# A change to a kernel

A Trainium2 kernel in raw Bass. Each change is traced through the code before it is run; then its result is given, and at the end why.

## The inputs

From the reference program:

~~~python
D_MODEL = 1024
BATCH = 1
SEQ = 512
DEPTH = 1
PLE_DIM = 256
M_HEADS = 4
M_HEAD_DIM = 128
M_WIDTH = M_HEADS * M_HEAD_DIM
M_CHUNK = 64
A_HEADS = 8
A_KV_GROUPS = 2
A_HEAD_DIM = 64
A_WIDTH = A_HEADS * A_HEAD_DIM
KV_WIDTH = A_KV_GROUPS * A_HEAD_DIM
CMP_BLOCK = 32
CMP_STRIDE = 16
CMP_HIDDEN = 128
SEL_BLOCK = 64
N_SELECT = 16
WINDOW = 512
A_Q_BLOCK = 32
ALIBI_MAX = 8.0
MIX_WIDTH = M_WIDTH + A_WIDTH
IN_WIDTH = 4 * M_WIDTH + 2 * M_HEADS + A_WIDTH + 6 * KV_WIDTH + 3 * A_HEADS
D_FF = 2048
CONV_WIDTH = 3
EPS = 1e-6
NEG = -1e30
BIG = 1e30
DEPTH_2 = 2
GRID_W = 64
N_META = 16
HEAD_DIM = 64
ATTN_HEADS = 8
ATTN_KV_HEADS = 2
ATTN_GROUP = ATTN_HEADS // ATTN_KV_HEADS
ATTN_WIDTH = ATTN_HEADS * HEAD_DIM
ATTN_KV_WIDTH = ATTN_KV_HEADS * HEAD_DIM
NA_HEADS = 8
NA_WIDTH = NA_HEADS * HEAD_DIM
NA_KH_MAX = 8
NA_KW = 16
Q_BLOCK = 128
ROPE_THETA = 10000.0
IN_COLS = ATTN_WIDTH * 2 + ATTN_KV_WIDTH * 2 + NA_WIDTH * 4 + D_MODEL * 2
_drawn_inputs = setup_inputs
def setup_inputs(seed=0):
    out = dict(first_inputs(seed))
    for name, value in second_inputs(seed + 1).items():
        if name != "x":
            out[name + "_2"] = value
    return out
def setup_inputs(seed=0):
    import zlib
    import numpy as np
    out = dict(_drawn_inputs(seed))
    spreads = {}
    factors = {'mlstm_norm_g': 3.014,
     'cmp_pos_k': 8.0,
     'cmp_pos_v': 8.0,
     'conv_b': 6.287,
     'ple_norm_g': 7.346,
     'norm_g_2': 6.982,
     'q_norm_g_2': 8.0,
     'k_norm_g_2': 8.0,
     'na_rpb_2': 8.0}
    for name, (base, spread) in spreads.items():
        noise = np.random.default_rng([zlib.crc32(name.encode()), seed]).standard_normal(out[name].shape)
        drawn = base * np.exp(spread * noise) if base else spread * noise
        out[name] = __import__('jax').numpy.asarray(drawn.astype(out[name].dtype))
    for name, factor in factors.items():
        out[name] = (out[name] * factor).astype(out[name].dtype)
    return out
~~~

## The kernel

This version passes the check below. Parts that the changes do not touch are left out, as marked.

~~~python
import math
from contextlib import ExitStack
import concourse.bass as bass
import numpy as np
from concourse import mybir
F32, F32R, BF16 = mybir.dt.float32, mybir.dt.float32r, mybir.dt.bfloat16
ALU, ACT, AX = mybir.AluOpType, mybir.ActivationFunctionType, mybir.AxisListType
P = 128
S, D = 512, 1024
KT, TT = D // P, S // P
EPS, NEG = 1e-6, -1e30
PLE, FF = 256, 2048
MH, MD = 4, 128
AH, AG, AD = 8, 2, 64
NH = 8
CB, CS, CH = 32, 16, 128
NC = (S - CB) // CS + 1
MW, AW, KW = MH * MD, AH * AD, AG * AD
Z_MQ, Z_MK, Z_MV, Z_MO = 0, MW, 2 * MW, 3 * MW
Z_MI = 4 * MW
Z_AQ = Z_MI + 2 * MH
Z_KC = Z_AQ + AW
Z_VC, Z_KS, Z_VS, Z_KX, Z_VX = (Z_KC + i * KW for i in range(1, 6))
Z_AG = Z_KC + 6 * KW
FOUR_ROWS = 4 * 4 * S
META = 16
T2 = S + META
HALF = T2 // 2
ROW = 576
GW, ROWS = 64, S // 64
NAW = 16
QB = P // ROWS
C_QA, C_KA, C_VA, C_ZA = 0, 512, 640, 768
# ... lines 34 to 39 stand in the diff
    dist = (S - P) + q[:, None] - np.arange(S)[None, :]
    out["ndist"] = np.where(dist >= 0, -dist, NEG)
    head = (q[:, None] // AD) * (AH // AG) + np.arange(AH // AG)[None, :]
    out["qscale"] = AD ** -0.5 * 2.0 ** (head + 1.0)
    out["later"] = np.where(q[None, :] >= q[:, None], 0.0, NEG)
    t = (np.arange(TT)[None, :] * P + q[:, None])[:, :, None, None]
    end = np.arange(32)[None, None, None, :] * CS + CB - 1
    slope = (2.0 ** -(np.arange(AH) + 1.0))[None, None, :, None]
    ok = (end <= t) & (np.arange(32) < NC)
    out["cbias"] = np.where(ok, -slope * (t - end), NEG) + 0 * slope
    out["cvalid"] = (ok + 0 * end)[:, :, 0, :]
    out["hsel"] = (q[:, None] // AD == np.arange(2)[None, :])
    blk = q[:, None] // META
    out["own_pair"] = (blk % 2 * 4 + blk // 2 == np.arange(AH)[None, :])
    out["own_head"] = (blk == np.arange(AH)[None, :])
    out["spread"] = ((q[:, None] % 64 == q[None, :] % META) & (q[:, None] % 64 < META))
    inv = (np.float32(10000.0) ** (-np.arange(0, 32, 2, dtype=np.float32) / np.float32(32))).astype(np.float32)
    n = np.arange(S)
    row = np.concatenate([n % ROWS, np.zeros(META, int)]).astype(np.float32)
    col = np.concatenate([n // ROWS, np.zeros(META, int)]).astype(np.float32)
    ang = np.concatenate([row[None] * inv[:, None]] * 2 + [col[None] * inv[:, None]] * 2)
    out["cos"] = np.tile(np.cos(ang), (2, 1))
    out["sin"] = np.tile(np.sin(ang), (2, 1)) * np.where(q[:, None] % 32 < 16, -1.0, 1.0)
    cc, jj = (q // ROWS)[:, None], (np.arange(2 * P) // ROWS)[None, :]
    for name, b in (("na_first", 0), ("na_inner", 1), ("na_last", GW // QB - 1)):
        c, j = QB * b + cc, QB * b - 8 + jj
        start = np.clip(c - NAW // 2, 0, GW - NAW)
        out[name] = np.where((j >= start) & (j < start + NAW), 0.0, NEG)
    sel = np.zeros((P, MH, P))
    for h in range(MH):
        sel[h, h] = 1.0
    out["pick"] = sel
    return {k: np.asarray(v, np.float32).reshape(P, -1) for k, v in out.items()}
PARAMS = [("ln1", 8), ("ln2", 8), ("ple", 8), ("fin1", 8), ("conv_w", 48), ("conv_b", 16), ("mnorm", 4),
          ("pe_k", 32), ("pe_v", 32), ("gate_b", 2), ("norm_a", 8), ("norm_b", 8), ("fin2", 8),
          ("qg_a", 1), ("qg_b", 1), ("kg_a", 1), ("kg_b", 1)]
def offsets(pairs):
    at, out = 0, {}
    for name, n in pairs:
        out[name] = (at, n)
        at += n
    return out, at
class Tally:
    def step(self, *operands, **options):
        return self
    matmul = transpose = activation = dma_start = then_inc = wait_ge = memset = step
    tensor_tensor = tensor_scalar = scalar_tensor_tensor = tensor_copy = reciprocal = step
    stream_shuffle = reduce_max = reduce_sum = tensor_tensor_scan = tensor_tensor_reduce = step
# ... lines 88 to 93 left out
    def wait_ge(self, sem, value):
        if self.passed.get(sem.name, 0) < value:
            self.e.wait_ge(sem, value)
            self.passed[sem.name] = value
# ... lines 98 to 113 left out
    def at(self, *event):
        return self.sem, self.value[event] if self.counted else self.value.get(event, self.step)
# ... lines 116 to 120 left out
    def at(self, *event):
        for s in self.signals:
            if s.has(*event):
                return s.at(*event)
        assert not self.signals[0].counted, event
        return self.signals[0].at(*event)
# ... lines 127 to 141 left out
def program(nc, A):
    ctx = ExitStack()
    with ctx:
        def semaphore(name):
            return ctx.enter_context(nc.semaphore(name))
        PE, AC, DV, PO, SP = queues = [Queue(e, n) for e, n in (
            (nc.tensor, "pe"), (nc.scalar, "act"), (nc.vector, "dve"), (nc.gpsimd, "pool"), (nc.sync, "sp"))]
# ... lines 149 to 168 left out
        def place(name, shape, dt, at):
            t = nc.alloc_sbuf_tensor_at(name, shape, dt, offset=at)
            n = 2 if dt == BF16 else 4
            return t, at + n * math.prod(shape[1:]) + (-n * math.prod(shape[1:])) % 64
# ... lines 173 to 191 left out
        ident, ones = fixed("identity", [P, P]), fixed("ones", [P, P])
# ... lines 193 to 207 left out
        bank = ctx.enter_context(nc.psum_tensor("bank", [P, 8, 512], F32))
        x_rows, _ = place("x_rows", [P, TT, D], F32, g_at)
        c = R
        mqT, c = place("mq", [P, MH, S], F32, c)
        mkT, c = place("mk", [P, MH, S], F32, c)
        mv, c = place("mv", [P, TT, MH, MD + 1], F32, c)
        mo, c = place("mo_gate", [P, TT, MW], F32, c)
        g4, c = place("gate_rows", [MH, 5, S], F32, c)
        ag_rows, _ = place("branch_gate_rows", [P, S], F32, c)
        negM, c = place("neg_M", [P, S], F32, c)
        decay, c = place("decay", [P, 2, S], F32, c)
        WT, c = place("mlstm_weights", [P, 2, TT, S], F32, c)
        assert c <= R_END, c
        row_1, pieces_1 = WT[:, :, TT - 1, 0:S // 2], [WT[:, i, TT - 1, 0:S // 2] for i in range(2)]
        gr = {n: g4[:, i, :] for i, n in enumerate(("f", "a", "b", "i", "m"))}
        c = g_at
        aqT, c = place("aq", [P, 4, S], F32, c)
        kvT, c = place("kv", [P, 4, S], F32, c)
        vs, c = place("vs", [P, 2, TT, KW], F32, c)
        ag, c = place("ag", [P, TT, 3 * AH], F32, c)
        col4, c = place("gate_columns", [P, 3, TT, MH], F32, c)
        msq, c = place("m_square", [P, 2, TT, MH], F32, c)
        late, c = place("later", [P, P], F32, c)
        pick, c = place("pick", [P, MH, P], F32, c)
        den, c = place("mlstm_den", [P, 4], F32, c)
        diag0, c = place("diag0", [P, 2, P], F32, c)
        msq_of, c = place("square_scratch", [P, P], F32, c)
        ndist, c = place("distance", [P, S], F32, c)
        cb, c = place("cmp_bias", [P, TT, AH * 32], F32, c)
        cv, c = place("cmp_valid", [P, TT, 32], F32, c)
        cw2, c = place("cmp_w2", [P, 2, 2 * AD], F32, c)
        assert c <= g_end, c - g_at
        vT, _ = place("v_features", [P, S], F32, work_at)
        c = work_at
        block, c = place("cmp_blocks", [P, CB // 2, 2 * NC], F32, c)
        hid, c = place("cmp_hidden", [P, 4, 32], F32, c)
        assert c <= R
        nsa_at = R + 3 * FOUR_ROWS + 4 * TT * MH * (MD + 1)
        a_sum, c = place("a_features", [P, 4, S], F32, R)
        sc_s, pr_s, pt_s = ([[None] * 2 for _ in range(2)] for _ in range(3))
        pr_at, pt_at, sc_at = c, R + 2 * FOUR_ROWS, work_at
        for n in range(2):
            for g in range(2):
                pr_s[n][g], pr_at = place(f"probs{n}_{g}", [P, S], F32, pr_at)
                pt_s[n][g], pt_at = place(f"probsT{n}_{g}", [P, TT, P], F32, pt_at)
                sc_s[n][g], sc_at = place(f"scores{n}_{g}", [P, S], F32, sc_at)
        assert pr_at <= R + 2 * FOUR_ROWS and pt_at <= nsa_at - FOUR_ROWS and sc_at <= R
        nstat, c = place("softmax_stats", [P, 6, 3, AH], F32, nsa_at)
        part, c = place("branch_part", [P, 512], F32, c)
        m_rows = [None, None]
        for n in range(2):
# ... lines 259 to 265 stand in the diff
        masks, after_masks = place("na_masks", [P, 3, 2 * P], F32, c)
        mask_at = R_END - 3 * 2 * 2 * P - 2 * P
        mask_at -= mask_at % 64
        maskb, c = place("na_mask16", [P, 3, 2 * P], BF16, mask_at)
        idb, _ = place("ident16", [P, P], BF16, c)
        c = R
        NB = 3
        conv, acc_, th = [None] * NB, [None] * NB, [None] * NB
        for n in range(NB):
            conv[n], c = place(f"conv_in{n}", [P, S + 2], F32, c)
            acc_[n], c = place(f"conv_out{n}", [P, S], F32, c)
            th[n], c = place(f"conv_tanh{n}", [P, S], F32, c)
        gate, c = place("ple_gate", [P, 4, S], F32, c)
        row_2, c = place("norm_row", [P, S], F32, c)
        assert c <= nsa_at
        A_hi, c = place("a_hi", [P, 4, S], F32R, after_masks)
        A_lo, c = place("a_lo", [P, 4, S], F32R, c)
        assert wide_end <= after_masks
        for n in range(2):
            n_factor[n], c = place(f"branch_factor{n}", [P, 4, P], F32, c)
        assert c <= R_END, (c, R_END)
        pp, c = place("p_projected", [P, KT, S], F32, after_masks)
        gain_sq = [None, None]
        for n in range(2):
            gain_sq[n], c = place(f"gained_squares{n}", [P, S], F32, c)
        assert c <= mask_at
        acc_g = tmp
        class Layer:
            pass
        layers, g_at_of = [], (h_at, g_at)
        for l in range(2):
            y, L = Layer(), "ab"[l]
            layers.append(y)
            y.L, y.last, y.n_out = L, l == 1, S if l == 1 else T2
            y.oa_hi, c = place(f"oa_hi_{L}", [P, 4, ROW], F32R, g_at if y.last else h_at)
            y.oa_lo, c = place(f"oa_lo_{L}", [P, 4, ROW], F32R, c)
            ob_at = c
            y.ob_hi, c = place(f"ob_hi_{L}", [P, 4, ROW], F32R, c)
            y.ob_lo, c = place(f"ob_lo_{L}", [P, 4, ROW], F32R, c)
            y.vb, c = place(f"vb_{L}", [P, 5, NH * AD], F32, ob_at)
            npt2_at = c
            y.cos, near_wide_at = place(f"cos_{L}", [P, T2], F32, c)
            y.sin, c = place(f"sin_{L}", [P, T2], F32, near_wide_at)
            y.v_own, c = place(f"v_own_{L}", [P, NH * AD], F32, c)
            assert c <= (g_end if y.last else g_at)
            y.q_hi, y.q_lo = [place(f"q_{n}_{L}", [P, 4, ROW], F32R, g_at_of[l] + 16 * ROW * i)[0]
                              for i, n in enumerate(("hi", "lo"))]
            y.qT, c = place(f"q_{L}", [P, 4, T2], F32, R)
            y.kT, c = place(f"k_{L}", [P, T2], F32, c)
# ... lines 315 to 348 left out
            wide, wide_end = place(f"inverse_{L}", [P, NH * AD], F32, gpt_end)
            near_wide, _ = place(f"near_inverse_{L}", [P, NH * AD], F32, near_wide_at)
            y.wide = {"g": wide, "n": near_wide}
# ... lines 352 to 429 left out
        product = signal(PE, "product")
# ... lines 431 to 724 left out
        def dv_diag(name, pieces, root=1):
            n = TT // len(pieces)
            for i, piece in enumerate(pieces):
                ins = DV.e.tensor_tensor(piece.rearrange("p (t q) -> p t q", t=n), ident[:, :].unsqueeze(1).broadcast_to([P, n, P]),
                                         var[:, root, n * i:n * i + n].unsqueeze(2).broadcast_to([P, n, P]), ALU.mult)
# ... lines 730 to 751 left out
        def sp_x_in():
            sp_table("ident", ident[:, :], ident_in)
# ... lines 754 to 798 left out
        def pe_x_in():
            for f in range(2):
                for t in range(TT):
                    b = TT * f + t
                    PE.wait_ge(*ident_in.at("ident"))
                    PE.wait_ge(*x_in[t][f].at())
                    for k in range(4):
                        ins = PE.e.transpose(bank[:, b, k * P:(k + 1) * P],
                                             x_rows[:, t, (4 * f + k) * P:(4 * f + k + 1) * P], ident[:, :])
# ... lines 808 to 868 left out
        def pe_gates():
# ... lines 870 to 883 left out
            for t in range(TT):
                ins = PE.e.transpose(bank[:, b, 32 * t:32 * t + 32], ag_rows[64:96, t * P:(t + 1) * P], ident[64:96, 64:96])
            ins.then_inc(*gates_turned())
        def pe_rows():
            PE.wait_ge(*row_step.at("f"))
            b = pe_bank(dense_1, "rows turned")
            for n, name in enumerate(("i", "m")):
                for t in range(TT):
                    ins = PE.e.transpose(bank[:, b, (n * TT + t) * MH:(n * TT + t + 1) * MH],
                                         gr[name][:, t * P:(t + 1) * P], ident[0:MH, 0:MH])
# ... lines 894 to 1030 left out
        def dv_mlstm_steps():
# ... lines 1032 to 1069 left out
            for t in range(TT):
# ... lines 1071 to 1076 left out
                DV.e.tensor_tensor(g, g, msq[:, 0, t, :].unsqueeze(2).broadcast_to([P, MH, MD]), ALU.mult).then_inc(*mo_made(t))
# ... lines 1078 to 1131 left out
        def dv_compress_steps():
            for n in range(2):
# ... lines 1134 to 1138 left out
                for g in range(AG):
                    rows = slice(g * AD, (g + 1) * AD)
                    for odd in range(2):
                        own = slice(odd * AD, (odd + 1) * AD)
                        ins = DV.e.tensor_tensor(block[own, :, g * NC:(g + 1) * NC], bass_windows(kvT[rows, n, odd:]),
                                                 pe[rows, odd::2].unsqueeze(2).broadcast_to([AD, CB // 2, NC]), ALU.add)
# ... lines 1145 to 1173 left out
        def pe_rest_steps():
# ... lines 1175 to 1179 left out
            for n in range(2):
# ... lines 1181 to 1192 left out
                for t in range(TT):
                    ins = PE.e.transpose(bank[:, b, t * P:(t + 1) * P], vT[:, t * P:(t + 1) * P], ident[:, :])
# ... lines 1195 to 1256 left out
        units_n = [u for t in range(TT) for u in [(t, 0, 0)] + [(t, br, j) for br in (1, 2) for j in range(0, 4, per_bank[t])]]
        number_n = {u: i for i, u in enumerate(units_n)}
# ... lines 1259 to 1263 left out
        n_factor_made = signal(AC, "n_factor_made")
        n_valued, n_stat, n_out = signal(PE, "n_valued"), signal(DV, "n_stat"), signal(DV, "n_out")
# ... lines 1266 to 1268 left out
        def is_last(unit):
            t, br, j0 = unit
            return br == 0 or j0 + per_bank[t] == 4
# ... lines 1272 to 1275 left out
        def pe_nsa_score(unit):
# ... lines 1277 to 1279 left out
            if i > 1:
                before = units_n[i - 2]
# ... lines 1282 to 1294 left out
        def dv_nsa_score(unit):
            t, br, j0 = unit
            i, n = number_n[unit], (t + 1) * P
            sc, b = sc_s[i % 2], score_bank(i)
            if i > 1:
                before = units_n[i - 2]
                DV.wait_ge(*(exp_of(before) if before[1] else n_soft.at("p", before[0])))
            DV.wait_ge(*n_scored.at(*unit))
            if t > 1:
                DV.wait_ge(*n_stat.at(t - 2, br, "inverse"))
            if br:
                for jj, g, h in heads_of(unit):
                    cols = slice(jj * n, (jj + 1) * n)
                    DV.e.tensor_tensor_reduce(sc[g][:, cols], bank[:, b + g, cols], ndist[:, S - n:S], -2.0 ** -(h + 1), 3e38,
                                              ALU.add, ALU.min, nstat[:, t % 2, br, h:h + 1]).then_inc(*n_taken(t, br, h))
                return
            for x in range(AH):
                ins = DV.e.scalar_tensor_tensor(sc[0][:, 32 * x:32 * x + 32], bank[:, b + x // 4, x % 4 * 32:x % 4 * 32 + 32],
                                                2.0 ** -(x + 1), cb[:, t, 32 * x:32 * x + 32], ALU.mult, ALU.add)
            ins.then_inc(*n_taken(t, 0, 0))
            s3 = sc[0][:, 0:256].rearrange("p (h n) -> p h n", h=AH)
            DV.wait_ge(*n_taken.at(t, 0, 0))
            DV.e.reduce_max(nstat[:, t % 2, 0, :], s3, AX.X).then_inc(*n_soft("max", t))
            DV.wait_ge(*n_soft.at("max", t))
            DV.e.tensor_tensor(s3, s3, nstat[:, t % 2, 0, :].unsqueeze(2).broadcast_to([P, AH, 32]),
                               ALU.subtract).then_inc(*n_soft("less", t))
            p3 = pr_s[i % 2][0][:, 0:256].rearrange("p (h n) -> p h n", h=AH)
            if i > 1:
                DV.wait_ge(*n_turned.at(i - 2, 0))
            DV.wait_ge(*n_exp.at(t, 0, 0))
            DV.e.reduce_sum(nstat[:, 2 + t % 2, 0, :], s3, AX.X).then_inc(*n_soft("sum", t))
            DV.e.tensor_tensor(p3, s3, cv[:, t, :].unsqueeze(1).broadcast_to([P, AH, 32]), ALU.mult).then_inc(*n_soft("p", t))
        def ac_nsa_score(unit):
            t, br, j0 = unit
            i, n = number_n[unit], (t + 1) * P
            sc = sc_s[i % 2]
            if br == 0:
                AC.wait_ge(*n_soft.at("less", t))
                AC.e.activation(sc[0][:, 0:256], sc[0][:, 0:256], ACT.Exp).then_inc(*n_exp(t, 0, 0))
                return
            for jj, g, h in heads_of(unit):
                cols = slice(jj * n, (jj + 1) * n)
                if i > 1:
                    for side in (g,) if units_n[i - 2][1] else (0, 1):
                        AC.wait_ge(*n_turned.at(i - 2, side))
                AC.wait_ge(*n_taken.at(t, br, h))
                AC.e.activation(pr_s[i % 2][g][:, cols], sc[g][:, cols], ACT.Exp, bias=nstat[:, t % 2, br, h:h + 1], scale=-1.0,
                                accum_out=nstat[:, 2 + t % 2, br, h:h + 1]).then_inc(*n_exp(t, br, h))
        def pe_nsa_factors(unit):
            t, br, j0 = unit
# ... lines 1345 to 1369 stand in the diff
                DV.wait_ge(*n_soft.at("sum", t))
            else:
                DV.wait_ge(*exp_of(unit))
            if t > 1:
                DV.wait_ge(*n_factor_made.at(t - 2, br, "wide"))
            DV.e.reciprocal(nstat[:, 4 + t % 2, br, :], nstat[:, 2 + t % 2, br, :]).then_inc(*n_stat(t, br, "inverse"))
            DV.wait_ge(*n_stat.at(t, br, "inverse"))
            DV.e.tensor_tensor(nstat[:, 4 + t % 2, br, :], nstat[:, 4 + t % 2, br, :], ag[:, t, :].rearrange("p (h b) -> p b h", b=3)[:, br, :],
                               ALU.mult).then_inc(*n_stat(t, br, "gated"))
        def ac_a_high(t):
            tile = slice(t * P, (t + 1) * P)
            AC.wait_ge(*n_out.at(t, 2, "added"))
            AC.e.activation(A_hi[:, :, tile], a_sum[:, :, tile], ACT.Copy).then_inc(*h_high("a", t))
        def pe_nsa_turn(unit):
            t, br, j0 = unit
            i = number_n[unit]
            pr = pr_s[i % 2]
            factors = i > 0 and is_last(units_n[i - 1])
            if factors:
# ... lines 1389 to 1395 stand in the diff
                    PE.wait_ge(*n_soft.at("p", t))
                    for x in range(4):
                        ins = PE.e.transpose(bank[0:32, 4 + g, x * P:(x + 1) * P], pr[0][:, (4 * g + x) * 32:(4 * g + x + 1) * 32],
                                             ident[:, :])
                else:
                    for jj in range(per_bank[t]):
                        PE.wait_ge(*n_exp.at(t, br, 4 * g + j0 + jj))
                        for k in range(t + 1):
                            cols = slice((jj * (t + 1) + k) * P, (jj * (t + 1) + k + 1) * P)
                            ins = PE.e.transpose(bank[:, 4 + g, cols], pr[g][:, cols], ident[:, :])
                ins.then_inc(*n_turned(i, g))
        def flip(unit, g):
            t, br, j0 = unit
            n = per_bank[t] * (t + 1) if br else TT
            rows = slice(0, P if br else NC)
            return pt_s[number_n[unit] % 2][g][rows, 0:n, :].rearrange("p t q -> p (t q)"), bank[rows, 4 + g, 0:n * P]
        def exped_with(i):
            return [u for u in units_n[i + (i > 0):i + 2] if is_last(u)]
# ... lines 1414 to 1428 stand in the diff
                if ready != units_n[0]:
                    ac_nsa_wide(ready)
# ... lines 1431 to 1442 stand in the diff
            pt = pt_s[i % 2]
            if unit == units_n[-1]:
                pe_nsa_factors(unit)
            if j0 == 0 and o:
                PE.wait_ge(*n_out.at(*divmod(o - 1, 3), "out"))
            for g in range(2):
                PE.wait_ge(*n_flip.at(i, g))
            for jj in range(per_bank[t] if br else 4):
                cols = slice((j0 + jj) * P, (j0 + jj + 1) * P)
                for k in range(t + 1 if br else 1):
                    for g in range(2):
                        rows = slice(g * AD, (g + 1) * AD)
                        if br:
                            ins = PE.e.matmul(bank[rows, 1, cols], vs[:, br - 1, k, rows], pt[g][:, jj * (t + 1) + k, :],
                                              start=k == 0, stop=k == t)
                        else:
                            ins = PE.e.matmul(bank[rows, 1, cols], vcn[0:NC, rows], pt[g][0:NC, jj, :], start=True, stop=True)
# ... lines 1460 to 1467 stand in the diff
            t, br, j0 = unit
# ... lines 1469 to 1475 stand in the diff
            total, of_branch = a_sum[:, :, t * P:(t + 1) * P], part[:, :].rearrange("p (j q) -> p j q", j=4)
            DV.e.tensor_tensor(of_branch if br else total, bank[:, 1, :].rearrange("p (j q) -> p j q", j=4),
                               n_factor[o % 2][:, :, :], ALU.mult).then_inc(*n_out(t, br, "out"))
            if br:
                DV.wait_ge(*n_out.at(t, br, "out"))
                DV.e.tensor_tensor(total, total, of_branch, ALU.add).then_inc(*n_out(t, br, "added"))
        def pe_mlstm_out_steps():
            for k in range(4):
                b = pe_bank(dense_n, "m feat", k)
                for t in range(TT):
                    ins = PE.e.transpose(bank[:, b, t * P:(t + 1) * P], mo[:, t, k * P:(k + 1) * P], ident[:, :])
                ins.then_inc(*product("m feat", k))
                yield
            yield from pe_residual_steps(dense_n, "mix m", h_of("m"), 4, S)
        def ac_mlstm_out_steps():
            for k in range(4):
                if k > 1:
                    AC.wait_ge(*h_high.at("m", k - 2))
                    AC.wait_ge(*h_low.at("m", k - 2))
                ac_copy(m_rows[k % 2][:, :], bank[:, bank_of["m feat", k], :], ("m feat", k), param("mnorm", k))
                AC.wait_ge(*evac_a.at("m feat", k))
                AC.e.activation(H_hi[:, k, 0:S], m_rows[k % 2][:, :], ACT.Copy).then_inc(*h_high("m", k))
                yield
            yield from ac_residual_steps("mix m", S)
        def dv_mlstm_out_steps():
            for k in range(4):
                yield
            yield from dv_residual_steps("mix m", S)
        def po_mlstm_out():
            for k in range(4):
                PO.wait_ge(*evac_a.at("m feat", k))
                PO.wait_ge(*h_high.at("m", k))
                PO.e.tensor_tensor(H_lo[:, k, 0:S], m_rows[k % 2][:, :], H_hi[:, k, 0:S].bitcast(F32),
                                   ALU.subtract).then_inc(*h_low_p("m", k))
        def a_low(engine, t):
            tile = slice(t * P, (t + 1) * P)
            engine.wait_ge(*h_high.at("a", t))
            return engine.e.tensor_tensor(A_lo[:, :, tile], a_sum[:, :, tile], A_hi[:, :, tile].bitcast(F32), ALU.subtract)
        def pe_nsa():
            fence(PE, "mlstm")
            fill = pe_mlstm_out_steps()
            filled(units_n, first_steps(fill, 11), 11, pe_nsa_score, pe_nsa_turn, pe_nsa_value, apart=True)
            for t, br, j0 in units_n[-2:]:
                PE.wait_ge(*n_taken.at(t, br, heads_of((t, br, j0))[-1][2]))
            drain(fill)
            PE.close("nsa")
        def nsa_steps(fill, value, *stages_):
            given = 0
            for step in range(len(units_n) + 3):
                for stage_, behind in stages_:
                    if 0 <= step - behind < len(units_n):
                        stage_(units_n[step - behind])
                if step > 2:
                    value(units_n[step - 3])
                while given < 11 * min(step, len(units_n)) // len(units_n):
                    next(fill)
                    given += 1
        def ac_nsa():
            fence(AC, "mlstm")
            fill = ac_mlstm_out_steps()
            nsa_steps(fill, ac_nsa_value, (ac_nsa_turn, 2), (ac_nsa_score, 0), (ac_nsa_widen, 2))
            ac_a_high(TT - 1)
            drain(fill)
            AC.close("nsa")
        def dv_nsa():
            fence(DV, "mlstm")
            fill = dv_mlstm_out_steps()
            nsa_steps(fill, dv_nsa_value, (dv_nsa_score, 0), (dv_nsa_turn, 2))
            a_low(DV, TT - 1).then_inc(*h_low_d("a", TT - 1))
            drain(fill)
            DV.close("nsa")
        def po_nsa():
            fence(PO, "mlstm")
            po_mlstm_out()
            for t in range(TT - 1):
                a_low(PO, t).then_inc(*h_low_p("a", t))
            PO.close("nsa")
        A_in = A_hi, A_lo, lambda k: (h_low_p.at("a", TT - 2), h_low_d.at("a", TT - 1))
# ... lines 1554 to 1560 stand in the diff
        def ac_mix_out():
            fence(AC, "nsa")
            drain(ac_residual_steps("ln2", S, gain="ln2", squares=True))
            AC.close("mix_out")
        def dv_mix_out():
            fence(DV, "nsa")
            drain(dv_residual_steps("ln2", S, gain="ln2", squares=True))
            DV.close("mix_out")
        p_in, masks_in, conv_zero = landing("p_in"), landing("masks_in"), signal(PO, "conv_zero")
        g_conv, g_step, g_tanh = signal(AC, "g_conv"), signal(DV, "g_step"), signal(AC, "g_tanh")
        g_high, g_low = signal(AC, "g_high"), signal(DV, "g_low")
        H2 = h_of("ln2")
        def g_of(p_):
            return G_hi, G_lo, lambda k: (g_high.at(KT * p_ + k), g_low.at(KT * p_ + k))
        def sp_ffn():
            sp_fetch(first_unit["ffn"] + RING)
            fence(SP, "nsa")
            SP.e.dma_start(p_rows[:, :, :], A["p"].rearrange("(t q) d -> q t d", q=P)).then_inc(*p_in("p"))
            SP.e.dma_start(meta[:, :], A["meta"][:, :]).then_inc(*p_in("meta"))
            for n, name in enumerate(("na_first", "na_inner", "na_last")):
                sp_table(name, masks[:, n, :], masks_in)
        def pe_ffn():
            for p_ in range(2):
                for c in range(KT * p_, KT * p_ + KT):
                    w = pe_unit()
                    banks = [pe_bank(dense_6, "gate", c), pe_bank(dense_6, "val", c)]
                    pe_features(H2, KT, w, [columns(0)], S, banks[:1]).then_inc(*product("gate", c))
                    if c == 0:
                        pe_sums("ln2", S)
                    pe_features(H2, KT, w, [columns(P)], S, banks[1:]).then_inc(*product("val", c))
                    unit_end[w[2]] = ("val", c)
                    if c == 0:
                        pe_row("ln2", [row_2[:, :]])
                drain(pe_residual_steps(dense_6, "ple" if p_ else "half", g_of(p_), KT, S))
        def ac_ffn():
            fence(AC, "mix_out", [PE])
            ac_row("ln2", [row_2[:, :]])
            def conv_in(c):
                n = c % NB
                if c >= NB:
                    AC.wait_ge(*g_high.at(c - NB))
                    AC.wait_ge(*g_low.at(c - NB))
                AC.wait_ge(*evac_d.at("gate", c))
                AC.e.activation(acc_[n][:, :], conv[n][:, 2:S + 2], ACT.Identity, scale=param("conv_w", 32 + c),
                                bias=param("conv_b", c)).then_inc(*g_conv(c))
            def tanh(c):
                n = c % NB
                AC.wait_ge(*g_step.at(c, 2))
                AC.e.activation(th[n][:, :], acc_[n][:, :], ACT.Tanh, scale=0.5).then_inc(*g_tanh(c))
# ... lines 1610 to 1680 left out
        def po_ffn():
# ... lines 1682 to 1684 left out
            PO.e.tensor_copy(idb[:, :], ident[:, :])
# ... lines 1686 to 1699 left out
        def pe_ple():
            PE.wait_ge(*p_in.at("meta"))
            for q in range(4):
# ... lines 1703 to 1711 left out
                if q == 0:
                    for k in range(2):
                        b = pe_bank(dense_6, "p", k)
                        for t in range(TT):
                            ins = PE.e.transpose(bank[:, b, t * P:(t + 1) * P], p_rows[:, t, k * P:(k + 1) * P], ident[:, :])
                        ins.then_inc(*product("p", k))
                    PE.wait_ge(*mean_made.at("ple"))
                    for k in range(KT):
                        ins = PE.e.transpose(bank[:, 7, k * META:(k + 1) * META], meta[:, k * P:(k + 1) * P],
                                             ident[0:META, 0:META])
# ... lines 1722 to 1913 left out
        def pe_z_steps(l, half_):
            y, act = layers[l], h_of("norm_" + layers[l].L)
            for a in range(2):
                w = pe_unit()
                for jj in range(2):
                    key = ("z", l, half_, 2 * a + jj)
                    b = pe_bank(dense_l[l], *key)
                    pe_features(act, KT, w, [columns(jj * P)], y.n_out, [b]).then_inc(*product(*key))
# ... lines 1922 to 1925 left out
        def ac_z_steps(l, half_):
            y = layers[l]
            n = y.n_out
# ... lines 1929 to 1937 left out
        def dv_z_steps(l, half_):
            y = layers[l]
            n = y.n_out
# ... lines 1941 to 2023 left out
        def dv_rope(l, r, dst):
# ... lines 2025 to 2029 left out
            DV.e.stream_shuffle(y.rsin[:, :], gained_r[n][:, :], SWAP).then_inc(*rope_step(l, r, 0))
# ... lines 2031 to 2036 left out
        def dv_keys(l):
# ... lines 2038 to 2042 left out
            DV.e.scalar_tensor_tensor(y.ks[:, 0, 0:TT, :], bank[:, 7, 0:2 * TT].rearrange("p (t g) -> p t g", t=TT), 1.0 / AD,
                                      var[:, 7, 0:TT].unsqueeze(2).broadcast_to([P, TT, 2]), ALU.mult, ALU.add)
# ... lines 2045 to 2061 left out
        def pe_values(l):
# ... lines 2063 to 2065 left out
            for t in range(TT):
                PE.e.transpose(bank[:, b4, t * P:(t + 1) * P], y.z[:, 1, t * P:(t + 1) * P], ident[:, :])
            PE.e.transpose(bank[0:META, b4 + 1, 0:P], y.z[:, 1, S:T2], ident[:, :]).then_inc(*product("va", l))
        def dv_scaled_keys(l):
# ... lines 2070 to 2073 left out
            DV.e.tensor_copy(kw.rearrange("p t (g d) -> p t g d", g=2), y.ks[:, 1, 0:TT, :].unsqueeze(3).broadcast_to([P, TT, 2, AD]))
            DV.e.tensor_copy(y.z[:, 0, P:2 * P].rearrange("p (g d) -> p g d", g=2),
                             y.ks[:, 1, TT, :].unsqueeze(2).broadcast_to([P, 2, AD])).then_inc(*k_wide(l))
# ... lines 2077 to 2100 left out
        def pe_scaled_keys(l):
# ... lines 2102 to 2104 left out
            for t in range(TT):
                PE.e.transpose(bank[:, b4, t * P:(t + 1) * P], y.z[:, t, 0:P], ident[:, :])
            PE.e.transpose(bank[:, b4 + 1, 0:META], y.z[0:META, 0, P:2 * P], ident[0:META, 0:META]).then_inc(*product("kscale", l))
        def dv_queries(l, j):
# ... lines 2109 to 2118 left out
            if j % 2:
                cols = slice(2 * j - 2, 2 * j + 2)
                DV.wait_ge(*q_summed.at(l, j + 1))
                DV.e.tensor_tensor(y.rs[:, 0, 0:TT, cols],
                                   bank[:, 7, 16:16 + TT * AH].rearrange("p (t x) -> p t x", t=TT)[:, :, cols],
                                   var[:, 6, 0:TT].unsqueeze(2).broadcast_to([P, TT, 4]), ALU.add).then_inc(*q_mean(l, j))
# ... lines 2125 to 2238 left out
        def dv_layer_row(l):
# ... lines 2240 to 2246 left out
            DV.e.tensor_scalar(y.row[0:META, S:T2], ident[0:META, 0:META], var[0:META, 1, TT:TT + 1], None, ALU.mult)
# ... lines 2248 to 2256 left out
        def dv_qkv(l, fill):
# ... lines 2258 to 2277 left out
            for g in range(2):
                ins = DV.e.tensor_tensor(y.v_own[:, :].rearrange("p (j g d) -> p g j d", j=4, g=2)[:, g, :, :],
                                         bank[:, b, g * AD:(g + 1) * AD].unsqueeze(1).broadcast_to([P, 4, AD]),
                                         own_pair[:, 4 * g:4 * g + 4].unsqueeze(2).broadcast_to([P, 4, AD]), ALU.mult)
# ... lines 2282 to 2335 left out
        def dv_meta_probs(l, ph, t, qn, scale=None):
            y = layers[l]
            st, pm_, sm = y.stat[0:qn, t % 2, :, :], y.pm[t % 2], meta_view(t, qn)
            if scale is not None:
                DV.e.tensor_tensor(pm_[0:qn, :, :], sm, scale.unsqueeze(2).broadcast_to([qn, AH, META]),
# ... lines 2341 to 2343 left out
            DV.e.tensor_tensor(pm_[0:qn, :, :], sm, st[:, 1, :].unsqueeze(2).broadcast_to([qn, AH, META]),
# ... lines 2345 to 2351 left out
        def pe_meta_turn(l, ph, t, qn):
            at = 2 * P + t % 2 * P
            PE.wait_ge(*m_exp.at(l, ph, t))
            PE.e.transpose(bank[:, 7, at:at + qn], layers[l].pm[t % 2][0:qn, :, :].rearrange("p x m -> p (x m)"),
                           ident[0:qn, 0:qn]).then_inc(*m_turned(l, ph, t))
# ... lines 2357 to 2371 left out
        def dv_tile_out(l, ph, t, qn, first, dst):
# ... lines 2373 to 2385 left out
            if first:
                ins = DV.e.tensor_tensor(dst.rearrange("p (h d) -> p h d", h=AH),
                                         bank[0:qn, 6, 0:NH * AD].rearrange("p (h d) -> p h d", h=AH),
                                         src.unsqueeze(2).broadcast_to([qn, AH, AD]), ALU.mult)
# ... lines 2390 to 2409 left out
        def pe_inverse(l, ph, t):
            for j in range(4):
                PE.wait_ge(*inverse_wide.at(l, ph, t))
                ins = PE.e.transpose(bank[:, 4, j * P:(j + 1) * P], layers[l].wide[ph][:, j * P:(j + 1) * P], ident[:, :])
            ins.then_inc(*product("inverse", l, ph, t))
        def ac_inverse(l, ph, t):
# ... lines 2416 to 2418 left out
            AC.e.activation(layers[l].wide[ph][:, :].rearrange("p (x d) -> p x d", x=AH),
                            layers[l].stat[:, t % 2, 5, :].unsqueeze(2).broadcast_to([P, AH, AD]), ACT.Copy).then_inc(*inverse_wide(l, ph, t))
# ... lines 2421 to 2425 left out
        def pe_gqa(l, fill):
# ... lines 2427 to 2454 left out
            def turn(item):
# ... lines 2456 to 2462 left out
                for k in range(TT):
                    ins = PE.e.transpose(bank[:, 4 + i % 2, k * P:(k + 1) * P], y.gpr[i % 3][:, k * P:(k + 1) * P], ident[:, :])
# ... lines 2465 to 2603 left out
        def pe_meta_queries(l, fill):
# ... lines 2605 to 2617 left out
            for k in range(TT):
                PE.e.transpose(bank[:, 4, k * P:(k + 1) * P], y.gpr[n % 3][:, k * P:(k + 1) * P], ident[:, :])
            PE.e.transpose(bank[0:META, 7, P:2 * P], y.pm[0][:, 0, :], ident[:, :]).then_inc(*mq_turned(l))
# ... lines 2621 to 2628 left out
            PE.e.transpose(bank[:, 5, 0:P], y.gpt[(n + 1) % 3][:, 0, :], ident[:, :]).then_inc(*product("meta rows", l))
# ... lines 2630 to 2680 left out
        def ac_gated_features(l, after):
            y, n = layers[l], layers[l].n_out
# ... lines 2683 to 2686 left out
        def dv_gated_features(l, after):
            y, n = layers[l], layers[l].n_out
# ... lines 2689 to 2704 left out
        def po_gated_features(l):
            y, n = layers[l], layers[l].n_out
# ... lines 2707 to 2729 left out
        def dv_near_meta(l):
            y = layers[l]
            DV.wait_ge(*product.at("meta features", l))
# ... lines 2733 to 2735 left out
        def ac_near_high(l, k):
            y, n = layers[l], layers[l].n_out
# ... lines 2738 to 2741 left out
        def dv_near_low(l, k):
            y, n = layers[l], layers[l].n_out
# ... lines 2744 to 2757 left out
        def pe_na(l, fill):
# ... lines 2759 to 2767 left out
            def score(item):
# ... lines 2769 to 2780 left out
                for view in views:
                    PE.e.matmul(view, idb[:, :], maskb[:, which, m0:m0 + kn].unsqueeze(1).broadcast_to([P, 2, kn]), start=True,
# ... lines 2783 to 2791 left out
            def turn(item):
# ... lines 2793 to 2799 left out
                for r, (p0, pn, _) in enumerate(bands[t]):
                    for n in range(2):
                        at = (2 * r + n) * P
                        ins = PE.e.transpose(bank[0:pn, 4 + i % 2, at:at + P], y.npr[i % 4][:, n, p0:p0 + pn], ident[:, :])
# ... lines 2804 to 2833 left out
            if not y.last:
# ... lines 2835 to 2841 left out
                for k in range(4):
                    ins = PE.e.transpose(bank[:, 7, k * META:(k + 1) * META], y.ometa[:, k * P:(k + 1) * P], ident[0:META, 0:META])
                ins.then_inc(*product("meta features", l))
# ... lines 2845 to 2850 left out
        def near_read(l):
            return product.at("tile", l, "n", TT - 1) if layers[l].last else product.at("meta features", l)
# ... lines 2853 to 2903 left out
        def dv_na(l, fill):
# ... lines 2905 to 2909 left out
            DV.e.tensor_tensor(y.v_own[:, :].rearrange("p (h d) -> p h d", h=NH), bank[:, 6, :].rearrange("p (h d) -> p h d", h=NH),
                               own_head.unsqueeze(2).broadcast_to([P, NH, AD]), ALU.mult).then_inc(*evac_d("vown2", l))
# ... lines 2912 to 2992 left out
        def pe_mixed_steps(l):
# ... lines 2994 to 2997 left out
            for q in range(4):
                for kind, kts in (("mg", KT), ("mo", 4)):
                    for which in range(2):
                        act = act_h if kind == "mg" else act_o[which]
                        w = pe_unit()
                        for j in range(2):
# ... lines 3004 to 3006 left out
                            pe_features(act, kts, w, [columns(j * P)], y.n_out, [b]).then_inc(*product(*key))
# ... lines 3008 to 3011 left out
        def ac_mixed_steps(l):
            y = layers[l]
            n = y.n_out
# ... lines 3015 to 3033 left out
        def dv_mixed_steps(l):
            y = layers[l]
            n = y.n_out
# ... lines 3037 to 3066 left out
        def pe_mixed(l, mix):
            y = layers[l]
            drain(mix)
            for k, _ in enumerate(pe_residual_steps(dense_m[l], mixed_after(l), mixed_of(l), KT, y.n_out)):
# ... lines 3071 to 3073 left out
        def ac_mixed(l, mix):
# ... lines 3075 to 3077 left out
            drain(ac_residual_steps(mixed_after(l), y.n_out, gain=None if y.last else "norm_b", squares=True,
                                    after=ac_gained if y.last else None))
            AC.close(("mixed", l))
        def dv_mixed(l, mix):
# ... lines 3082 to 3093 left out
            drain(dv_residual_steps(mixed_after(l), y.n_out, gain=None if y.last else "norm_b", squares=True,
# ... lines 3095 to 3101 left out
        def pe_rows_out(f, ks, tiles):
            for t in tiles:
# ... lines 3104 to 3109 left out
                for k in ks:
                    PE.wait_ge(*gained.at(k))
                    ins = PE.e.transpose(bank[:, b, k % 4 * P:(k % 4 + 1) * P], Y[:, k, t * P:(t + 1) * P], ident[:, :])
# ... lines 3113 to 3231 left out
def kernel(**inputs):
# ... lines 3233 to 3261 left out
    w_o_attn = f["w_o_attn_2"].reshape(2, AG, 4, AD, D).transpose(0, 2, 1, 3, 4).reshape(2, AW, D)
    w_out = f["w_out"][0]
    w_out = _np.concatenate([w_out[:MW], w_out[MW:].reshape(AG, 4, AD, D).transpose(1, 0, 2, 3).reshape(AW, D)])
# ... lines 3265 to 3280 left out
~~~

## The check

Each version is built for the chip and then run in the instruction-level simulator with its race detector on. The run must end, and the outputs must be finite and agree with the reference within bounds. A version can fail by a data race, a semaphore race, a deadlock, NaN or inf, wrong values, a read of memory that it has not written, or a refusal by the build. The simulator fills memory that was never written with NaN and refuses most reads of bytes that still belong to an earlier tile.

## Change 1, to the kernel above

~~~diff
--- before.py
+++ after.py
@@ -34,6 +34,7 @@
 C_QB, C_KB, C_VB, C_ZB, C_GA, C_GB = 1280, 1792, 2304, 2816, 3328, 4352
 DCP = 2 * NAW - 1 + 16
 SWAP = [(i + 16) % 32 for i in range(32)]
+LANE = [[j] * 32 for j in range(4)]
 def constants():
     q = np.arange(P)
     out = {"ident": np.eye(P)}
@@ -259,7 +260,7 @@
             m_rows[n], c = place(f"m_features{n}", [P, S], F32, c)
         n_wide, n_factor = [None, None], [None, None]
         for n in range(2):
-            n_wide[n], c = place(f"branch_inverse{n}", [P, AW], F32, c)
+            n_wide[n], c = place(f"branch_inverse{n}", [P, P], F32, c)
         wide_end = c
         p_rows, c = place("p_rows", [P, TT, PLE], F32, nsa_at)
         meta, c = place("meta_rows", [META, D], F32, c)
@@ -1345,25 +1346,25 @@
             wide = n_wide[(3 * t + br) % 2]
             PE.wait_ge(*n_flip.at(number_n[unit], 0))
             PE.wait_ge(*n_factor_made.at(t, br, "wide"))
-            for j in range(4):
-                ins = PE.e.transpose(bank[:, 4, j * P:(j + 1) * P], wide[:, j * P:(j + 1) * P], ident[:, :])
-            ins.then_inc(*product("n factors", t, br))
+            PE.e.transpose(bank[:, 4, 0:P], wide[:, :], ident[:, :]).then_inc(*product("n factors", t, br))
         def ac_nsa_wide(unit):
             t, br, j0 = unit
             n = 3 * t + br
             if n > 1:
                 AC.wait_ge(*product.at("n factors", *divmod(n - 2, 3)))
             AC.wait_ge(*n_stat.at(t, br, "gated"))
-            AC.e.activation(n_wide[n % 2][:, :].rearrange("p (j g d) -> p g j d", j=4, g=2),
-                            nstat[:, 4 + t % 2, br, :].rearrange("p (g j) -> p g j", g=2).unsqueeze(3).broadcast_to([P, 2, 4, AD]),
+            AC.e.activation(n_wide[n % 2][:, :].rearrange("p (g r j) -> p g r j", g=2, j=4),
+                            nstat[:, 4 + t % 2, br, :].rearrange("p (g j) -> p g j", g=2).unsqueeze(2).broadcast_to([P, 2, 16, 4]),
                             ACT.Copy).then_inc(*n_factor_made(t, br, "wide"))
-        def ac_nsa_factors(unit):
+        def dv_nsa_factors(unit):
             t, br, j0 = unit
             n = 3 * t + br
             if n > 1:
-                AC.wait_ge(*n_out.at(*divmod(n - 2, 3), "out"))
-            AC.wait_ge(*product.at("n factors", t, br))
-            AC.e.activation(n_factor[n % 2][:, :, :].rearrange("p j q -> p (j q)"), bank[:, 4, :], ACT.Copy).then_inc(*n_factor_made(t, br, "features"))
+                DV.wait_ge(*n_out.at(*divmod(n - 2, 3), "out"))
+            DV.wait_ge(*product.at("n factors", t, br))
+            for j in range(4):
+                ins = DV.e.stream_shuffle(n_factor[n % 2][:, j, :], bank[:, 4, 0:P], LANE[j])
+            ins.then_inc(*n_stat(t, br, "features"))
         def dv_nsa_inverse(unit):
             t, br, j0 = unit
             if br == 0:
@@ -1389,7 +1390,7 @@
                 pe_nsa_factors(units_n[i - 1])
             for g in (1, 0) if factors else (0, 1):
                 if factors and g == 0:
-                    PE.wait_ge(*n_factor_made.at(*units_n[i - 1][:2], "features"))
+                    PE.wait_ge(*n_stat.at(*units_n[i - 1][:2], "features"))
                 elif i:
                     PE.wait_ge(*n_flip.at(i - 1, g))
                 if br == 0:
@@ -1414,15 +1415,12 @@
         def ac_nsa_turn(unit):
             i = number_n[unit]
             dst, src = flip(unit, 0)
-            if i > 1 and is_last(units_n[i - 1]):
-                ac_nsa_factors(units_n[i - 1])
             if i > 1:
                 AC.wait_ge(*n_valued.at(i - 2))
             AC.wait_ge(*n_turned.at(i, 0))
             AC.e.activation(dst, src, ACT.Copy).then_inc(*n_flip_a(i, 0))
             if i == 0:
                 ac_nsa_wide(unit)
-                ac_nsa_factors(unit)
         def ac_nsa_widen(unit):
             i = number_n[unit]
             for ready in exped_with(i):
@@ -1431,12 +1429,16 @@
         def dv_nsa_turn(unit):
             i = number_n[unit]
             dst, src = flip(unit, 1)
+            if i > 1 and is_last(units_n[i - 1]):
+                dv_nsa_factors(units_n[i - 1])
             for ready in exped_with(i):
                 dv_nsa_inverse(ready)
             if i > 1:
                 DV.wait_ge(*n_valued.at(i - 2))
             DV.wait_ge(*n_turned.at(i, 1))
             DV.e.tensor_copy(dst, src).then_inc(*n_flip_d(i, 1))
+            if i == 0:
+                dv_nsa_factors(unit)
         def pe_nsa_value(unit):
             t, br, j0 = unit
             i, o = number_n[unit], 3 * t + br
@@ -1460,8 +1462,6 @@
             ins.then_inc(*n_valued(i))
         def ac_nsa_value(unit):
             i = number_n[unit]
-            if unit == units_n[-1]:
-                ac_nsa_factors(unit)
             if i and units_n[i - 1][1] == 2 and is_last(units_n[i - 1]):
                 ac_a_high(units_n[i - 1][0])
         def dv_nsa_value(unit):
@@ -1469,7 +1469,9 @@
             i, o = number_n[unit], 3 * t + br
             if not is_last(unit):
                 return
-            DV.wait_ge(*n_factor_made.at(t, br, "features"))
+            if unit == units_n[-1]:
+                dv_nsa_factors(unit)
+            DV.wait_ge(*n_stat.at(t, br, "features"))
             DV.wait_ge(*n_valued.at(i))
             if br == 2 or br and t:
                 DV.wait_ge(*n_out.at(*((t, 1) if br == 2 else (t - 1, 2)), "added"))
@@ -1554,7 +1556,7 @@
         def pe_mix_out():
             PE.wait_ge(*x_added.at("mix m", KT - 2))
             PE.wait_ge(*n_flip.at(len(units_n) - 1, 1))
-            PE.wait_ge(*n_factor_made.at(TT - 1, 2, "features"))
+            PE.wait_ge(*n_stat.at(TT - 1, 2, "features"))
             PE.wait_ge(*n_out.at(TT - 1, 2, "out"))
             drain(pe_residual_steps(dense_6, "ln2", A_in, 4, S))
             PE.close("mix_out")
~~~

### Trace

1. The diff, in order:
- `LANE`: four shuffle masks, each 32 copies of lane j.
- `branch_inverse{n}` shrinks from [P, AW=512] to [P, 128] F32.
- `pe_nsa_factors`: one transpose into bank 4, columns 0:128, instead of four.
- `ac_nsa_wide`: new layout (g r j).
- `ac_nsa_factors` becomes `dv_nsa_factors`: four `stream_shuffle`s from bank 4 into `n_factor`, signalled on `n_stat(..., "features")`.
- `pe_nsa_turn`: the g=0 wait moves to `n_stat`.
- `ac_nsa_turn` loses the factor copies; `dv_nsa_turn` gains them before the inverses, and at the end for i=0.
- `ac_nsa_value` loses the last-unit copy, `dv_nsa_value` gains it.
- `pe_mix_out` waits on `n_stat`.

2. Values. The new wide column is g*64 + r*4 + j and holds head 4g+j. After the transpose, partition g*64 + r*4 + j holds that head. Partitions 32q+j for j in 0..3 hold r=0 (q even) or r=8 (q odd), with g = q//2. `LANE[j]` copies partition 32q+j over quadrant q, so partition p of `n_factor[:, j, :]` gets head 4*(p//64)+j. The old layout j*128 + g*64 + d gave the same. The numbers agree.

3. Shapes. The activation output view is [P, 2, 16, 4]; its input is (p g j) unsqueezed at 2 and broadcast to [P, 2, 16, 4]. They match. The space shrinks, and `wide_end <= after_masks` becomes easier to satisfy.

4. Operand legality. The Trainium skill's page on VectorE lists STREAM_SHUFFLE at 1x for any-PSUM, and VectorE may read PSUM. There is one PSUM input, F32, and an SBUF destination; each shuffle stays inside its quadrants. This closes.

5. Bank 4 reuse. PE writes the factors after `n_flip.at(i-1, 0)`, DV reads them after `product`, and PE's g=0 transposes wait for "features", carried by the last shuffle `ins`. DVE is strict FIFO, so the last increment covers the earlier three. `n_factor` is rewritten only after `n_out(n-2, "out")`, and its reader waits for "features". No unordered access appears here.

6. Does the move between engines keep the queues free of a cycle? The printed queue orders are:
- AC: `nsa_steps(fill, ac_nsa_value, (ac_nsa_turn, 2), (ac_nsa_score, 0), (ac_nsa_widen, 2))`: at step s, turn(s-2), then score(s).
- DV: `(dv_nsa_score, 0), (dv_nsa_turn, 2)`: at step s, score(s), then turn(s-2).
The factors of unit i-1 are now made in DV turn(i), hence after DV score(i+2). Formerly they were made in AC turn(i), ahead of AC score(i+2).

7. What can DV score(i+2) wait for? For br in 1, 2 it waits for the exponentials of unit i, `n_scored`, and an inverse of tile t-2. For br == 0 it also has `DV.wait_ge(*n_exp.at(t, 0, 0))`, the exponential of its own unit, issued by AC in score(i+2), behind AC turn(i). AC turn(i) waits `n_turned.at(i, 0)`. PE gives that after its g=0 transposes, which wait for "features" of unit i-1 whenever unit i-1 is last of its branch.

8. The unit numbers decide whether both conditions coincide. The definition of `per_bank` is left out, but scores use `cols = slice(jj * n, (jj + 1) * n)` in 512-column buffers with n = 128(t+1), and `flip` slices `per_bank[t] * (t + 1)` of TT=4 tiles. The fitting counts are at most 4, 2, 1, 1; full use gives exactly these. The units are then:
- t=0: 0 (0,0,0), 1 (0,1,0), 2 (0,2,0).
- t=1: 3 (1,0,0), 4 (1,1,0), 5 (1,1,2), 6 (1,2,0), 7 (1,2,2).
- t=2: 8 (2,0,0), 9..12, 13..16.
- t=3: 17 (3,0,0), 18..25.

9. First trips. Step 2 on DV: score(2), then turn(0), which copies unit 0's flip and then waits `product("n factors", 0, 0)`. PE issues that at the head of turn(1), needing AC flip(0,0) and the wide of unit 0, both from AC turn(0). PE scores up to unit 4 are possible by then, since DV has taken units 0 to 2. The PE offset inside `filled` is left out; a score lead of two is enough for this trip.
Step 3: unit 3 has br=0, so DV score(3) waits for AC score(3), behind AC turn(1). PE turn(1) g=0 needs features of unit 0, made on DV at the end of turn(0) in step 2. This trip closes.

10. Middle trip, step 8, unit 8 = (2,0,0), with i = 6 and i-1 = 5:
- DV issues score(8): it writes the scores, takes the maximum, subtracts, then blocks at `n_exp.at(2, 0, 0)`.
- AC at step 8 starts with turn(6): `AC.wait_ge(*n_turned.at(6, 0))`. Only afterwards comes score(8), which gives `n_exp(2, 0, 0)`.
- PE in turn(6): `is_last(units_n[5])` is j0 + per_bank = 2 + 2 == 4, true, so `factors` is true. It issues the factor transpose, does g=1, then waits at `PE.wait_ge(*n_stat.at(1, 1, "features"))` before g=0, so `n_turned(6, 0)` is not given.
- "features" of (1,1) is issued only by `dv_nsa_factors(units_n[5])` in DV turn(6), which follows DV score(8) in DV's queue.
The ring is DV → AC → PE → DV.

11. Could a line break the ring? The special calls cover only i == 0 and `units_n[-1]`, neither being unit 5. DV value(5) runs at step 8, also after score(8), and calls the factors only for the last unit. AC score(8) cannot overtake turn(6) in an in-order queue. In the earlier code AC made the factor copy itself at the head of turn(6), needing only `n_out` and the PE product, so no ring existed. This ring does not depend on the PE lead hidden in `filled`, since PE must pass turn(6) g=0 in any order.

12. Other trips. Unit 17: i = 15, unit 14 = (2,2,1) is not last, so no ring. The end: DV value(25) waits `product` for the last unit, which `pe_nsa_value` issues before its own flips and matmuls; that closes. `pe_mix_out` waits for an event that is issued.

13. Weighing. Values, legality and bank order hold. The ring at step 8 occurs on every schedule, because each edge is queue order or a printed wait; the only inferred number is `per_bank[1] = 2`. The forecast is a deadlock in the nsa phase, before any wrong value could reach an output.

Verdict before the run: it deadlocks (chance of passing: 6 in 100).

### Result

The version deadlocked.

~~~text
DeadlockException: Deadlock detected!
simulate(): machine quiescent with 42 timeline(s) still parked — deadlock:
  core 0 I-11110: parked on SemWait { wait: SyncWait { sync_type: semaphore, id: 166, ant_name: Some("n_turned"), wait_mode: sem_ge_imm, wait_value: Some(14), wait_reg: None }, receive_overhead_ns: 8 }
  core 0 I-13240: parked on SemWait { wait: SyncWait { sync_type: semaphore, id: 166, ant_name: Some("n_turned"), wait_mode: sem_ge_imm, wait_value: Some(14), wait_reg: None }, receive_overhead_ns: 11 }
  core 0 I-15963: parked on SemWait { wait: SyncWait { sync_type: semaphore, id: 106, ant_name: Some("evacuated_a"), wait_mode: sem_ge_imm, wait_value: Some(25), wait_reg: None }, receive_overhead_ns: 8 }
  core 0 I-1609: parked on SemWait { wait: SyncWait { sync_type: semaphore, id: 171, ant_name: Some("n_stat"), wait_mode: sem_ge_imm, wait_value: Some(15), wait_reg: None }, receive_overhead_ns: 29 }
  core 0 I-16112: parked on SemWait { wait: SyncWait { sync_type: semaphore, id: 105, ant_name: Some("product"), wait_mode: sem_ge_imm, wait_value: Some(54), wait_reg: None }, receive_overhead_ns: 0 }
[cut]
~~~

## Trying a fix

Step 10 found it. `n_stat` 15 is "features" of (1,1), wanted by PE; `n_turned` 14 is (6, 0), wanted by AC and, directly in `dv_nsa_score`, by DV. The rest is cut. The factor copy must precede DV score(8), as it formerly preceded AC score(8).

~~~diff
--- before.py
+++ after.py
@@ -1298,4 +1298,6 @@
             i, n = number_n[unit], (t + 1) * P
             sc, b = sc_s[i % 2], score_bank(i)
+            if i > 3 and is_last(units_n[i - 3]):
+                dv_nsa_factors(units_n[i - 3])
             if i > 1:
                 before = units_n[i - 2]
@@ -1430,6 +1432,4 @@
             i = number_n[unit]
             dst, src = flip(unit, 1)
-            if i > 1 and is_last(units_n[i - 1]):
-                dv_nsa_factors(units_n[i - 1])
             for ready in exped_with(i):
                 dv_nsa_inverse(ready)
~~~

At step 8 DV now shuffles the factors of unit 5 before score(8). Their product needs only the head of PE turn(6), fed by AC and DV work of steps 6 and 7. Unit 0, the last unit and the units between are each still served once. The risk is a hidden PE order: a score lead of four before a turn would close a new ring. Two score buffers and a turn two steps behind make that unlikely. Chance of passing: 85 in 100.

The patched version passed the check.

The run confirms that the earlier factor copy removes the deadlock and exposes no second fault; it was not run on a chip. The patch cures the fault and keeps the shuffles on DVE. It also makes each `dv_nsa_score` three units after a last unit other than unit 0 wait for that unit's factor product, where only the score of unit 8 needed the copy moved. Even there the copy need not precede the whole score, as the try said: standing inside it, before the wait for `n_turned.at(i - 2, 0)`, it would break this ring too. Nor is the rest of the message all cut: two more of its waits are printed, `evacuated_a` 25 and `product` 54, and they are not traced here. The forecast guessed at PE's left-out order in `filled`; no other printed place needs mending.

## Why change 1 failed

The rule is that work which a wait depends on must not stand behind that wait in one in-order queue. It comes from the code's own waits and from the strict FIFO that the Trainium skill's page on PSUM gives for VectorE. Before the change ScalarE copied the factors at the head of its turn, outside DVE's queue, so the blocked DVE score could not hold them back. A chip would hang too (not run).

The trace in hindsight. The trace's forecast was right, and steps 6 and 10 decided it: the factors came too late in DVE's queue.

Step 10 is false in "blocks at `n_exp.at(2, 0, 0)`" and in "The ring is DV → AC → PE → DV". DVE meets `n_turned.at(i - 2, 0)` first, so DVE and PE close the ring alone and ScalarE is a bystander; step 7 had omitted that wait. Step 7 is also false in "it waits for the exponentials of unit i" where unit i is of branch 0: there the score waits for `n_soft.at("p", before[0])`.

Step 12 is false in "issues before its own flips": `pe_nsa_factors` first waits for `n_flip` of side 0.

Step 8 inferred `per_bank`, and step 9 guessed at the PE lead. The counts in the message fit the inferred unit numbers. The values, layout and bank order that the trace found sound are borne out in the simulator by the patched version.

To carry over. When work moves from one in-order queue to another, check whether the new queue issues it behind a wait that needs that work's own signal, including at rare trips such as a branch-0 unit two after a turn that needs factors.
